# A change to a kernel

A Trainium2 kernel in Tile. Each change is traced through the code before it is run; then its result is given, and at the end why.

## The inputs

From the reference program:

~~~python
D_MODEL = 1024
BATCH = 1
SEQ = 128
DEPTH = 1
DEC_BATCH = 1
DEC_SEQ = 512
PAST_LEN = 256
GRID_W = 64
HEAD_DIM = 64
MIX_A = D_MODEL // 2
MIX_B = D_MODEL // 4
MIX_C = D_MODEL - MIX_A - MIX_B
N_HEADS_A = MIX_A // (2 * HEAD_DIM)
KEY_DIM_B = HEAD_DIM
VAL_DIM_B = HEAD_DIM
N_HEADS_B = MIX_B // VAL_DIM_B
N_HEADS_C = MIX_C // HEAD_DIM
N_KV_C = N_HEADS_C // 2
GQA_GROUP = N_HEADS_C // N_KV_C
D_FF = 4 * D_MODEL
Q_BLOCK = 128
CHUNK = 64
ROPE_THETA = 10000.0
ROPE_AXIS_PAIRS = HEAD_DIM // 4
ALPHA = (2 * DEPTH) ** 0.25
BETA = (8 * DEPTH) ** -0.25
LN_EPS = 1e-6
RMS_EPS = 1e-6
F_MIN = 1e-6
PROJ_SIZES = (MIX_A, MIX_A, MIX_A,
              N_HEADS_B * KEY_DIM_B, N_HEADS_B * KEY_DIM_B,
              N_HEADS_B * KEY_DIM_B,
              N_HEADS_B * VAL_DIM_B, N_HEADS_B * VAL_DIM_B,
              MIX_C, N_KV_C * HEAD_DIM, N_KV_C * HEAD_DIM)
N_IN = sum(PROJ_SIZES)
kernel_name = 'hybrid_diffusion_diffattn_hgrn2_gqa_step'
~~~

## The kernel

This version passes the check below. Parts that the changes do not touch are left out, as marked.

~~~python
import itertools
import math
from contextlib import ExitStack
import numpy as np
import concourse.bass as bass
import concourse.tile as tile
from concourse import mybir
from concourse._compat import with_exitstack
F32 = mybir.dt.float32
F32R = mybir.dt.float32r
U8 = mybir.dt.uint8
AF = mybir.ActivationFunctionType
ALU = mybir.AluOpType
AX = mybir.AxisListType
PSUM = bass.MemoryType.PSUM
P = 128
D = 1024
NK = D // P
NTOK = 640
NT = NTOK // P
# ... lines 21 to 24 left out
HD = 64
NHA = 4
NHB = 4
DFF = 4 * D
NF = DFF // P
HALF = NTOK // 2
ALPHA = 2.0 ** 0.25
# ... lines 32 to 38 left out
CH = 64
# ... lines 40 to 44 left out
NWS = 5
NWR = 2
WPOS = (0, 1, 3, 5)
COL_QA, COL_KA, COL_VA = 0, 512, 1024
COL_QB, COL_FF, COL_FB, COL_IB = 1536, 1792, 2048, 2304
COL_C = 2816
# ... lines 51 to 53 left out
def hybrid_layer_kernel(ctx: ExitStack, tc: tile.TileContext, T):
    nc = tc.nc
    V, A, G, PE = nc.vector, nc.scalar, nc.gpsimd, nc.tensor
    A.preload_act_table_set("natural_log_exp_and_others")
    const = ctx.enter_context(tc.tile_pool(name="const", bufs=1))
    right = ctx.enter_context(ExitStack())
    wp = right.enter_context(tc.tile_pool(name="wp", bufs=NWS, side="right"))
# ... lines 61 to 63 left out
    ident = ctile("ident", [P, P])
    sel = ctile("sel", [P, 2 * P], F32R)
    grows = ctile("grows", [P, D], F32R)
    eps = ctile("eps", [P, 1])
# ... lines 68 to 72 left out
    def split(hi, lo, src):
        A.copy(hi, src)
        V.tensor_tensor(lo, src, f32(hi), op=ALU.subtract)
    def wslots(name, src, cols, kper, row0=0, nslot=None, swap=False, pool=wp):
        n = sum(w for _, w in cols)
        nslot = nslot or NK // kper
        out = []
        for s in range(nslot):
            raw = pool.tile([P, kper * n], F32, tag="wr", name=f"{name}_r{s}", bufs=NWR)
            lo = pool.tile([P, kper * n], F32R, tag="wl", name=f"{name}_l{s}", bufs=NWS)
            hi = pool.tile([P, kper * n], F32R, tag="wh", name=f"{name}_h{s}", bufs=NWS)
            lv = lo.rearrange("p (k n) -> p k n", n=n)
            rv = raw.rearrange("p (k n) -> p k n", n=n)
            off = 0
            r0 = row0 + s * kper * P
            for c0, w in cols:
                nc.sync.dma_start(
                    rv[:, :, off : off + w],
                    src[r0 : r0 + kper * P, c0 : c0 + w].rearrange("(k p) n -> p k n", p=P),
                )
                off += w
            hv = hi.rearrange("p (k n) -> p k n", n=n)
            if swap:
                for k in range(kper):
                    h_, l_ = (v[:, k, 0:256].rearrange("p (h d c) -> p d h c", d=2, h=2) for v in (hv, lv))
                    split(h_, l_, rv[:, k, 0:256].rearrange("p (d h c) -> p d h c", d=2, h=2))
                if n > 256:
                    split(hv[:, :, 256:n], lv[:, :, 256:n], rv[:, :, 256:n])
            else:
                split(hi, lo, raw)
            for k in range(kper):
                out.append((hv[:, k, :], lv[:, k, :]))
        return out
    def mm3(ps, s, m, start, stop):
        PE.matmul(ps, s[0], m[0], start=start, stop=False)
        PE.matmul(ps, s[0], m[1], start=False, stop=False)
        PE.matmul(ps, s[1], m[0], start=False, stop=stop)
# ... lines 110 to 112 left out
    def ada_rows(r, ps, parts, bias=None):
# ... lines 114 to 137 left out
    NXT, NMISC, NADA = 1, 1, 1
    pp = startps.enter_context(tc.tile_pool(name="startps", bufs=1, space=PSUM, reuse_waits="tile"))
    with ExitStack() as sctx:
        sp = sctx.enter_context(tc.tile_pool(name="startsb", bufs=1, reuse_waits="tile"))
# ... lines 142 to 164 left out
        def ada_load(j):
            parts = []
            for s in range(2):
                raw = sp.tile([P, 4, 2, P], F32, tag="adar0", name=f"adaw{j}_{s}", bufs=12)
# ... lines 169 to 187 left out
        acc = [pp.tile([P, 512], F32, tag=f"acc{i}", name=f"acc{i}") for i in range(5)]
# ... lines 189 to 199 left out
        with tc.manual_schedule(engines={mybir.EngineType.PE}):
            for j in range(NK):
# ... lines 202 to 227 left out
                pm = pp.tile([P, 512], F32, tag="misc", name=f"psm{j}", bufs=NMISC)
# ... lines 229 to 243 left out
    p1 = big.enter_context(tc.tile_pool(name="p1", bufs=1, reuse_waits="tile"))
# ... lines 245 to 255 left out
    for i, kind in enumerate("bbq"):
        dst = b_tile(i) if kind == "b" else p1t("u4", [P, NTOK], name="b_q0")
        for sl, ps in ((slice(0, 384), acc[i][:, 0:384]), (slice(384, NTOK), acc[3 + i // 2][:, i % 2 * 256 : i % 2 * 256 + 256])):
# ... lines 259 to 267 left out
    pps = big.enter_context(tc.tile_pool(name="p1ps", bufs=2, space=PSUM, reuse_waits="tile"))
# ... lines 269 to 323 left out
        A.activation(t, t, AF.Exp, scale=-1.0)
        A.activation(t, t, AF.Ln, bias=one)
        A.activation(t, t, AF.Exp, scale=-1.0)
# ... lines 327 to 338 left out
        ps = ps_mm(f"ps{name}{a}")
# ... lines 340 to 354 left out
        V.tensor_tensor(q, q, t, op=ALU.mult)
    def tok_gemm(name, c0, dst, eng):
        wk = wslots(f"w{name}", T["w_in"], ((c0, 256),), 4)
# ... lines 358 to 372 left out
    for st in sts:
# ... lines 374 to 378 left out
    def b_scores(h):
# ... lines 380 to 382 left out
        src = bq[h // 2][(h % 2) * HD : (h % 2 + 1) * HD, :]
# ... lines 384 to 388 left out
        st = sts[h % 2]
# ... lines 390 to 399 left out
        V.tensor_tensor(qhat, qhat, q, op=ALU.mult)
        khts = []
        for p0, npair in GROUPS:
# ... lines 403 to 414 left out
            pt = ps_o(f"pskht{h}{p0}")
# ... lines 416 to 420 left out
            def blocks(dst, kt, qt, w, first, rows_=slice(0, P)):
                for i in range(n // w):
                    o = i * w % P
                    tc_ = slice(i * w, (i + 1) * w)
                    c0 = i * w // P * CH + i * w % CH
# ... lines 426 to 466 left out
    def b_state(h, parts):
        hc, att, qhat, dec, st, stn, khts = parts
# ... lines 469 to 488 left out
    def b_out(h, parts):
        hc, att, qhat, dec, st, stn, khts = parts
# ... lines 491 to 493 left out
        with tc.manual_schedule(engines={mybir.EngineType.PE}):
# ... lines 495 to 503 left out
    def b_final():
# ... lines 505 to 507 left out
        g1 = gb.rearrange("p t v -> p (t v)")
# ... lines 509 to 512 left out
        A.activation(ss, ss, AF.Ln, scale=1.0 / HD, bias=eps)
        A.activation(ss, ss, AF.Exp, scale=-0.5)
# ... lines 515 to 518 left out
        V.tensor_tensor(sq, sq, g1, op=ALU.mult)
        V.tensor_tensor(o1, o1, sq, op=ALU.mult)
        for i in range(2):
            pt = ps_s(f"psbt{i}")
# ... lines 523 to 534 left out
        V.tensor_tensor(dst, dst, tmp, op=ALU.add)
# ... lines 536 to 543 left out
        g.src = (ck, cv)
# ... lines 545 to 549 left out
        for dst, src in zip((g.ck, g.cv), g.src):
# ... lines 551 to 564 left out
        for lo, n, srcs in ((0, NLAT, [z[:, g.kcol : g.kcol + P] for z in g.z[1:]]),
                            (NLAT, NPAST, [g.ck[:, 0, :], g.ck[:, 1, :]])):
# ... lines 567 to 573 left out
    def queries(g, pairs):
        if not hasattr(g, "q"):
            g.q = {}
        for j, (col, ms) in enumerate(pairs):
# ... lines 578 to 580 left out
            for hf, (tag, m) in enumerate(ms):
                qd = p1t(g.qtags[tag], [P, NLAT], F32R, name=f"q{g.name}{tag}")
                ql = p1t(g.ltags[tag], [P, NLAT], F32R, name=f"ql{g.name}{tag}")
                src = pq[hf * HD : (hf + 1) * HD, :]
# ... lines 585 to 601 left out
        ps = ps_s(f"pss{name}")
        qs = slice((t - 1) * P, t * P)
        for lo, n in ((0, 512), (512, 256)):
# ... lines 605 to 611 left out
    def transpose_p(pr, name):
        tags = ("u4", "u5", "a_vh", "a_vl") if name[0] == "C" else ("u4", "u5")
        pT = p1t(tags[next(pt_count) % len(tags)], [P, NKC, P], name=f"pT{name}")
        for s in range(2):
            pt = ps_o(f"pst{name}{s}")
            for c in range(3):
                PE.transpose(pt[:, c * P : (c + 1) * P], pr[:, (3 * s + c) * P : (3 * s + c + 1) * P], ident)
            dst = pT[:, 3 * s : 3 * s + 3, :].rearrange("p c t -> p (c t)")
            if s:
                V.tensor_copy(dst, pt[:, 0:384])
            else:
                A.copy(dst, pt[:, 0:384])
        return pT
    def av(po, g, pT, c0, n):
        for c in range(NKC):
            PE.matmul(po, pT[:, c, :], vals(g, c, c0, n), start=(c == 0), stop=(c == NKC - 1))
    pt_count = itertools.count()
    p_count = itertools.count()
    def a_gemm(h):
# ... lines 631 to 633 left out
        wk = wslots(f"wa{h}", T["w_in"], [(c + h * P, P) for c in (COL_QA, COL_KA, COL_VA)], 2)
        def tile_(t):
            ps = ps_mm(f"psA{h}{t}")
            for k in range(NK):
                mm3(ps[:, 0:384], xcols(k, t * P, P), wk[k], k == 0, k == NK - 1)
            if t == 0:
                z = z_tile(g, t)
                A.copy(z[:, 0:384], ps[:, 0:384])
                nc.gpsimd.dma_start(T["new_a_k"][:, h * P : (h + 1) * P], z[:, P : 2 * P])
                nc.gpsimd.dma_start(T["new_a_v"][:, h * P : (h + 1) * P], z[:, 2 * P : 3 * P])
            else:
                z = z_tile(g, t)
                rope(z[:, 0:256], ps[:, 0:256], z[:, 256:512], t - 1, 4)
                A.copy(z[:, 256:384], ps[:, 256:384])
            g.z.append(z)
        g.tiles = [lambda t=t: tile_(t) for t in range(NT)]
# ... lines 650 to 653 left out
    def a_norm(g, h):
        A.activation(g.ss, g.ss, AF.Ln, scale=1.0 / P, bias=epsA)
        A.activation(g.ss, g.ss, AF.Exp, scale=-0.5)
        for lo, hi in ((0, 1), (1, NT)):
            po = ps_o(f"psao{h}{lo}")
            for t in range(lo, hi):
                V.tensor_scalar(g.o[:, t, :], g.o[:, t, :], g.ss[:, t : t + 1], None, op0=ALU.mult)
                PE.transpose(po[:, (t - lo) * P : (t - lo + 1) * P], g.o[:, t, :], ident)
            A.mul(mixed[:, blk[h], lo * P : hi * P], po[:, 0 : (hi - lo) * P], subc)
    def a_ctx(g, h):
        ps = ps_s(f"pscs{h}").rearrange("p (m k) -> p m k", m=2)
        for m in range(2):
            r = slice(m * HD, (m + 1) * HD)
# ... lines 667 to 671 left out
        for m in range(2):
            A.activation(pr[:, m * P : (m + 1) * P], ps[:, m, 0:P], AF.Exp, bias=nm[:, m : m + 1],
                         accum_out=sm[:, m : m + 1])
        V.reciprocal(sm, sm)
        V.tensor_tensor(sm, sm, cvec, op=ALU.mult)
        V.tensor_scalar(pr[:, P : 2 * P], pr[:, P : 2 * P], sm[:, 1:2], None, op0=ALU.mult)
        V.scalar_tensor_tensor(pr[:, 0:P], pr[:, 0:P], sm[:, 0:1], pr[:, P : 2 * P], op0=ALU.mult, op1=ALU.add)
        pt = ps_o(f"psct{h}")
        PE.transpose(pt[:, 0:P], pr[:, 0:P], ident)
        A.copy(pr[:, 2 * P : 3 * P], pt[:, 0:P])
# ... lines 682 to 685 left out
    def a_prep(g, h):
        queries(g, [(0, ((2 * (h % 2), 0), (2 * (h % 2) + 1, 1)))])
        keys(g)
        g.o = p1t(("ao", "ao2")[h % 2], [P, NT, P], name=f"ao{h}")
        g.ss = p1t("ass", [P, NT], bufs=2, name=f"ass{h}")
        g.rs = {}
    def a_unit(g, h, t):
        nm = f"A{h}{t}"
        def s1():
# ... lines 695 to 699 left out
            V.scalar_tensor_tensor(pr[0], pr[1], rs[:, 2:3], pr[0], op0=ALU.mult, op1=ALU.add)
            g.rs[t] = rs
            return pr[0]
        def s3(pT):
# ... lines 704 to 707 left out
            if t == NT - 1:
                a_norm(g, h)
        return s1, s3, nm
    def pipeline(units, pre, post):
        prs, pts = {}, {}
        for n in range(len(units) + 2):
            for f in pre.get(n, ()):
                f()
            if n < len(units):
                prs[n] = units[n][0]()
            m = n - 1
            if 0 <= m < len(units):
                pts[m] = transpose_p(prs.pop(m), units[m][2])
            m = n - 2
            if 0 <= m < len(units):
                units[m][1](pts.pop(m))
            for f in post.get(n, ()):
                f()
    def c_gemm():
# ... lines 727 to 729 left out
        wk = wslots("wc", T["w_in"], ((COL_C, 512),), 2)
        def tile_(t):
            ps = ps_mm(f"psC{t}")
            for k in range(NK):
                mm3(ps, xcols(k, t * P, P), wk[k], k == 0, k == NK - 1)
# ... lines 735 to 737 left out
            V.tensor_reduce(ss, sq.rearrange("p (g v) -> p g v", v=HD), axis=AX.X, op=ALU.add)
            A.activation(ss, ss, AF.Ln, scale=1.0 / HD, bias=eps)
            A.activation(ss, ss, AF.Exp, scale=-0.5)
# ... lines 741 to 749 left out
            for lo, n, gg in ((0, 4, qng), (256, 2, kng)):
                zz = zn[:, lo : lo + n * HD].rearrange("p (g v) -> p g v", v=HD)
                V.tensor_tensor(zz, zz, gg.rearrange("p (o v) -> p o v", o=1).to_broadcast([P, n, HD]), op=ALU.mult)
            if t == 0:
                A.copy(z[:, 384:512], ps[:, 384:512])
                nc.gpsimd.dma_start(T["new_c_k"], z[:, 256:384])
                nc.gpsimd.dma_start(T["new_c_v"], z[:, 384:512])
            else:
                rt = p1t("tmp", [P, GMAX], bufs=3, name=f"rt{t}")
                rope(z[:, 0:384], zn, rt, t - 1, 6)
                A.copy(z[:, 384:512], ps[:, 384:512])
            g.z.append(z)
        g.tiles = [lambda t=t: tile_(t) for t in range(NT)]
        return g
    def c_ctx(g):
        ps = ps_s("psccs").rearrange("p (n k) -> p n k", n=2)
        for j in range(4):
            n = j // 2
            r = slice(n * HD, (n + 1) * HD)
# ... lines 769 to 773 left out
        for j in range(4):
            A.activation(pr[:, j * P : (j + 1) * P], ps[:, j // 2, (j % 2) * P : (j % 2 + 1) * P], AF.Exp, bias=nm[:, j : j + 1],
# ... lines 776 to 779 left out
        pt = ps_o("pscct")
        for j in range(4):
            PE.transpose(pt[:, j * P : (j + 1) * P], pr[:, j * P : (j + 1) * P], ident)
        A.copy(pr, pt)
        po = ps_o("pscco")
        for j in range(4):
            v0 = g.vcol + (j // 2) * HD
            r = slice(j % 2 * HD, (j % 2 + 1) * HD)
            PE.matmul(po[r, j // 2 * P : (j // 2 + 1) * P], g.z[0][:, v0 : v0 + HD], pr[:, j * P : (j + 1) * P],
                      start=True, stop=True)
        A.copy(mixed[:, 6:8, 0:P], po[:, 0:256].rearrange("p (i n) -> p i n", i=2))
    def c_ctx_qk(g):
# ... lines 792 to 794 left out
        for i, c in enumerate((0, P, 256)):
            PE.transpose(pc[:, i * P : (i + 1) * P], g.z[0][:, c : c + P], ident)
        A.copy(g.cqk[:, 2, :], pc[:, 256:384])
        A.mul(g.cqk[0:HD, 0, :], pc[0:HD, 0:P], QSCALE)
        A.mul(g.cqk[0:HD, 1, :], pc[HD:P, 0:P], QSCALE)
        A.mul(cq[HD:P, 0, :], pc[0:HD, P : 2 * P], QSCALE)
        A.mul(cq[HD:P, 1, :], pc[HD:P, P : 2 * P], QSCALE)
# ... lines 802 to 805 left out
    def c_unit(g, t, j):
        nm = f"C{t}{j}"
        def s1():
# ... lines 809 to 813 left out
        def s3(pT):
# ... lines 815 to 820 left out
            for c in range(NKC):
                v = vals(g, c, n * HD, HD)
                for r, w in ((slice(0, HD), g.pT), (slice(HD, P), pT)):
                    PE.matmul(g.po[r, n * P : (n + 1) * P], v, w[:, c, :], start=(c == 0), stop=(c == NKC - 1))
            if j == 3:
                A.copy(mixed[:, 6:8, t * P : (t + 1) * P], g.po[:, 0:256].rearrange("p (i n) -> p i n", i=2))
        return s1, s3, nm
    brow = const.tile([P, 2 * P], F32, tag="brow", name="brow")
    G.memset(brow, 0.0)
    def ada_part(c0, ps, r, bias=None):
        parts = []
        for s, tag in enumerate(("wh", "wl")):
            raw = wp.tile([P, 4, 256], F32, tag=tag, name=f"wad{c0}_{s}", bufs=NWS)
            nc.sync.dma_start(raw, T["w_ada"][s * 512 : (s + 1) * 512, c0 : c0 + 256].rearrange("(k p) n -> p k n", p=P))
            parts += [raw[:, k, :] for k in range(4)]
        ada_rows(r, ps, parts, bias)
    def ada_cols(c0, dst, k0, bias, r):
        pm = ps_mm(f"psada{c0}")
        ada_part(c0, pm, r)
        pm = pm[:, 256:260]
        for i in range(2):
            PE.matmul(pm[:, 2 * i : 2 * i + 2], r[:, i * P : (i + 1) * P], selc, start=True, stop=True)
        for i in range(2):
            V.tensor_scalar(dst[:, k0 + i, :], pm[:, 2 * i : 2 * i + 2], colc[:, bias + k0 + i : bias + k0 + i + 1], None, op0=ALU.add)
    def gate_part(c0, getps, r, i, parts=None, ps=None):
        for p in (0, 16):
            nc.gpsimd.dma_start(brow[p : p + 2, :], T["b_ada"][:, c0 : c0 + 256].to_broadcast([2, 256]))
        if parts is None:
            ada_part(c0, getps(f"psadag{c0}"), r, brow)
        else:
            ada_rows(r, ps, parts, brow)
        g = grows[:, i * 256 : (i + 1) * 256]
        A.copy(g, r)
        V.scalar_tensor_tensor(g, f32(g), lows, r, op0=ALU.mult, op1=ALU.add)
    gr, parts, tok, wks = {}, {}, {}, {}
    def scores(h):
        parts[h] = b_scores(h)
    def load(name):
        if name == "q1":
            wks[name] = wslots("wq1", T["w_in"], ((COL_QB + P, P),), 8)
        elif name == "fb2":
            wks[name] = wslots("wfb2", T["w_in"], ((COL_FF + P, P), (COL_FB + P, P)), 4, swap=True)
        elif name == "ib":
            tok[name] = tok_gemm("ib", COL_IB, ib, A.copy)
        elif name == "gb":
            tok[name] = tok_gemm("gb", COL_IB + 256, gb, A.copy)
        else:
            gr[0] = a_gemm(0)
    def start(h):
        gr[h] = a_gemm(h) if h < NHA else c_gemm()
    def tiles(h, *ts):
        for t in ts:
# ... lines 873 to 886 left out
    def ada(i, tag):
        r = p1t(tag, [P, 2 * P], name=f"ada{i}")
        if i < 8:
            c, dst, bias = ((3, sh2, 21), (4, sc2, 29))[i // 4]
            ada_cols(c * D + i % 4 * 256, dst, i % 4 * 2, bias, r)
        else:
            gate_part(2 * D + i % 4 * 256, ps_mm, r, i % 4)
    gates(0)
    load("ib")
# ... lines 896 to 899 left out
    load("fb2")
# ... lines 901 to 907 left out
    load("q1")
    b_state(0, parts[0])
    gates(2)
    scores(1)
    load("gb")
# ... lines 913 to 916 left out
    b_out(0, parts[0])
    tok["gb"](4)
    b_state(1, parts[1])
# ... lines 920 to 923 left out
    b_out(1, parts[1])
# ... lines 925 to 928 left out
    load("a0")
# ... lines 930 to 934 left out
    b_state(2, parts[2])
# ... lines 936 to 939 left out
    b_state(3, parts[3])
    lam_()
    gr[0].tiles[4]()
    b_out(2, parts[2])
    prep(0)
    prep_ctx(0)
    nu = NT - 1
    units = [None] * (NHA * nu + 4 * nu)
    pre, post = {}, {}
    for h in range(NHA):
        for t in range(1, NT):
            n = h * nu + t - 1
            pre.setdefault(n, []).append(lambda n=n, h=h, t=t: units.__setitem__(n, a_unit(gr[h], h, t)))
    def put(n, *fs):
        post.setdefault(n, []).extend(fs)
    put(0, lambda: b_out(3, parts[3]))
# ... lines 956 to 973 left out
    put(8, lambda: start(3))
    put(8, lambda: tiles(3, 0))
    put(8, lambda: tiles(3, 1))
    put(9, lambda: tiles(3, 2))
    put(9, lambda: tiles(3, 3))
    put(10, lambda: tiles(3, 4))
    put(10, lambda: prep(3))
    put(10, lambda: prep_ctx(3))
    put(13, lambda: start(4))
    put(13, lambda: tiles(4, 0))
    put(13, lambda: tiles(4, 1))
    put(13, lambda: tiles(4, 2))
    put(13, lambda: tiles(4, 3))
    put(13, lambda: tiles(4, 4))
    put(14, lambda: prep(4))
    put(16, lambda: queries(gr[NHA], [(P, ((2, 1), (3, 1)))]))
    put(18, lambda: prep_ctx(4))
    put(19, lambda: ada(11, "b_k0"))
    put(20, lambda: ada(8, "b_k0"))
    for t in range(1, NT):
        for j in range(4):
            n = NHA * nu + (t - 1) * 4 + j
            pre.setdefault(n, []).append(lambda n=n, t=t, j=j: units.__setitem__(n, c_unit(gr[NHA], t, j)))
    pipeline(units, pre, post)
    a2 = ctile("a2", [P, NK, 2])
    b2 = ctile("b2", [P, NK, 2])
    for v in range(2):
        V.tensor_tensor(a2[:, :, v], sc2[:, :, v], colc[:, 0:8], op=ALU.mult)
        V.tensor_tensor(b2[:, :, v], sc2[:, :, v], colc[:, 8:16], op=ALU.mult)
# ... lines 1003 to 1012 stand in the diff
            split(mparts[lo][0][:, k], mparts[lo][1][:, k], mixed[:, blk[k], lo : lo + n])
    def mcols(k, t):
        h, l = mparts[0 if t < 3 else 384]
        c = t % 3 * P
        return (h[:, k, c : c + P], l[:, k, c : c + P])
    big.close()
    xnp = ctx.enter_context(tc.tile_pool(name="xnp", bufs=1, reuse_waits="tile"))
    xn = xnp.tile([P, NT, D], F32, tag="xn", name="xn")
# ... lines 1021 to 1027 stand in the diff
    psums = ctx.enter_context(ExitStack())
    fps = [psums.enter_context(tc.tile_pool(name="outps", bufs=8, space=PSUM, reuse_waits="tile"))]
# ... lines 1030 to 1049 stand in the diff
        return out
    def small(tag, shape, name, bufs=2):
        return rowp.tile(shape, F32, tag=tag, name=name, bufs=bufs)
    def residual(t, n, ps, grow, alpha):
        sl = slice(n * 512, (n + 1) * 512)
        g = grow[1 if t == 0 else 0]
        tmp = small("t2k", [P, 512], f"rt{alpha}{t}{n}", 3)
        V.tensor_tensor(tmp, ps, g, op=ALU.mult)
        if alpha is None:
            V.tensor_tensor(xn[:, t, sl], xn[:, t, sl], tmp, op=ALU.add)
        else:
            V.scalar_tensor_tensor(xn[:, t, sl], xn[:, t, sl], alpha, tmp, op0=ALU.mult, op1=ALU.add)
    stats = {}
    def half_stats(t, n, tagn):
        if n == 0:
            stats[t] = rowp.tile([P, 2, 6], F32, tag=f"bs{t}", name=f"bs{tagn}{t}")
        V.bn_stats(stats[t][:, n, :], xn[:, t, n * 512 : (n + 1) * 512])
    def mean_rstd(t, tagn):
        mv = small("mv", [P, 3], f"mv{tagn}{t}")
        V.bn_aggr(mv[:, 0:2], stats[t])
        A.activation(mv[:, 1:2], mv[:, 1:2], AF.Ln, bias=eps)
# ... lines 1071 to 1131 stand in the diff
            r = get(f"{nm}{q}")
# ... lines 1133 to 1296 stand in the diff
    l1 = [[hp.tile([P, NTOK], F32, tag=f"hid{NF - 8 + 2 * i + q}", name=f"{nm}{q}")[:, 0:512] for q in range(2)]
          for i, nm in enumerate(("ln1_g", "ln1_b"))]
    def alpha_rows():
        for i, nm in enumerate(("ln1_g", "ln1_b")):
            for q in range(2):
                nc.gpsimd.dma_start(l1[i][q], T[nm][:, q * 512 : (q + 1) * 512].to_broadcast([P, 512]))
                A.mul(l1[i][q], l1[i][q], ALPHA)
        for t in range(NT):
            for q in range(2):
                sl = slice(q * 512, (q + 1) * 512)
                V.tensor_tensor(xn[:, t, sl], xn[:, t, sl], l1[0][q], op=ALU.mult)
                V.tensor_tensor(xn[:, t, sl], xn[:, t, sl], l1[1][q], op=ALU.add)
        for i in range(NF - 8, NF - 4):
# ... lines 1310 to 1319 stand in the diff
                nc.sync.dma_start(raw, T["w_ff2"][i * P : (i + 2) * P, n * 512 : (n + 1) * 512].rearrange("(k p) n -> p k n", p=P))
                wk = [ep.tile([P, 2, 512], F32R, tag=f"w{p}{w % NWS}", name=f"wg{n}_{i}{p}") for p in "hl"]
                split(*wk, raw)
            if n == 0 and i in parked:
                nc.sync.dma_start(hid[i], parked[i])
            g = next(gs)
            hh, hl = (ep.tile([P, NTOK], F32R, tag=f"g{p}{g % 8}", name=f"g{p}{n}{i}") for p in "hl")
            split(hh, hl, hid[i])
            if n == 0 and m == 9:
                alpha_rows()
            wall.append([p[:, i % 2] for p in wk])
            hall.append((hh, hl))
            if m < last:
# ... lines 1333 to 1339 stand in the diff
        for t in range(NT):
            ts_ = slice(t * P, (t + 1) * P)
            for m in range(last, NF):
                mm3(acc[t], (hall[m][0][:, ts_], hall[m][1][:, ts_]), wall[m], False, m == NF - 1)
            residual(t, n, acc[t], g2r, None)
            half_stats(t, n, "b")
            if n == 1:
                nmu, rstd = mean_rstd(t, "b")
                for q in range(2):
                    sl = slice(q * 512, (q + 1) * 512)
                    V.scalar_tensor_tensor(xn[:, t, sl], xn[:, t, sl], nmu, l2[0][q], op0=ALU.add, op1=ALU.mult)
                for q in range(2):
                    sl = slice(q * 512, (q + 1) * 512)
                    V.scalar_tensor_tensor(xn[:, t, sl], xn[:, t, sl], rstd, l2[1][q], op0=ALU.mult, op1=ALU.add)
                    dst = T["y_prompt"] if t == 0 else T["y_sample"][(t - 1) * P : t * P, :]
                    nc.sync.dma_start(dst[:, sl], xn[:, t, sl])
_SHAPES = {
    "x_prompt": (128, 1024), "x_sample": (512, 1024),
    "cache_a_k": (256, 512), "cache_a_v": (256, 512), "cache_c_k": (256, 128), "cache_c_v": (256, 128),
    "state_b_fwd": (4, 64, 64), "state_b_bwd": (4, 64, 64), "c": (8, 128), "c_ctx": (8, 128),
    "w_ada": (1024, 6144), "b_ada": (1, 6144), "w_in": (1024, 3328), "w_out": (1024, 1024),
    "lam_q1": (1, 64), "lam_k1": (1, 64), "lam_q2": (1, 64), "lam_k2": (1, 64), "subln_g": (1, 128),
    "lb_logits_fwd": (4, 64), "lb_logits_bwd": (4, 64), "gnorm_g": (1, 64), "qnorm_g": (1, 64),
    "knorm_g": (1, 64), "ln1_g": (1, 1024), "ln1_b": (1, 1024), "ln2_g": (1, 1024), "ln2_b": (1, 1024),
    "w_ff1": (1024, 4096), "w_ff2": (4096, 1024),
}
_OUTS = [
    ("y_prompt", (128, 1024), (1, 128, 1024)), ("y_sample", (512, 1024), (1, 512, 1024)),
    ("new_a_k", (128, 512), (1, 1, 128, 4, 2, 64)), ("new_a_v", (128, 512), (1, 1, 128, 4, 128)),
    ("new_c_k", (128, 128), (1, 1, 128, 2, 64)), ("new_c_v", (128, 128), (1, 1, 128, 2, 64)),
    ("new_state_fwd", (4, 64, 64), (1, 1, 4, 64, 64)), ("new_state_bwd", (4, 64, 64), (1, 1, 4, 64, 64)),
]
def _constants():
# ... lines 1373 to 1387 left out
    scanm = np.ones((P, NTOK), f)
# ... lines 1389 to 1391 left out
def kernel(**inputs):
# ... lines 1393 to 1396 left out
    def add(name, a):
# ... lines 1398 to 1400 left out
    for name, shape in _SHAPES.items():
        add(name, np.asarray(inputs[name]).reshape(shape))
    add("b_ada8", np.asarray(inputs["b_ada"]).reshape(48, 128))
    add("ln1_g8", np.asarray(inputs["ln1_g"]).reshape(8, 128))
    add("ln1_b8", np.asarray(inputs["ln1_b"]).reshape(8, 128))
    for name, a in _constants().items():
        add(name, a)
    for name, shape, _ in _OUTS:
# ... lines 1409 to 1412 left out
    return tuple(r.results[0][f"out_{name}"].reshape(full) for name, _, full in _OUTS)
~~~

## The check

Each version is built for the chip and then run in the instruction-level simulator with its race detector on. The run must end, and the outputs must be finite and agree with the reference within bounds. A version can fail by a data race, a semaphore race, a deadlock, NaN or inf, wrong values, a read of memory that it has not written, or a refusal by the build. The simulator fills memory that was never written with NaN and refuses most reads of bytes that still belong to an earlier tile. Tile gives a tile its slot at its first write; tiles of one tag take their slots in the order in which the code first writes them, while other ready work may be reordered; a deadlock over slots is found when the kernel is built.

## Change 1, to the kernel above

~~~diff
--- before.py
+++ after.py
@@ -1003,10 +1003,14 @@
     V.tensor_tensor(b2, b2, sh2, op=ALU.add)
     right.close()
     out = ExitStack()
-    wop = out.enter_context(tc.tile_pool(name="wop", bufs=NWS, side="right", reuse_waits="tile"))
-    mparts = {}
+    wop = out.enter_context(tc.tile_pool(name="wop", bufs=1, side="right", reuse_waits="tile"))
+    wo_raw = wop.tile([P, 2, 1024], F32, tag="wr", name="wo_raw")
+    for i in (3, 0, 1, 2, 4):
+        wop.tile([P, 2, 1024], F32R, tag=f"w{i}", name=f"wo_{i}")
+    mparts, mpool = {}, {}
     for i, (lo, n) in enumerate(((384, 256), (0, 384))):
         mp = out.enter_context(tc.tile_pool(name=f"mxp{i}", bufs=1, side="right", reuse_waits="tile"))
+        mpool[lo] = mp
         mparts[lo] = [mp.tile([P, NK, n], F32R, tag=f"mx{p}", name=f"mx{p}{lo}") for p in "hl"]
     for lo, n in ((0, 384), (384, 256)):
         for k in range(NK):
@@ -1021,7 +1025,7 @@
     for t in range(NT):
         nc.gpsimd.dma_start(xn[:, t, :], T["x_prompt"] if t == 0 else T["x_sample"][(t - 1) * P : t * P, :])
     rowp = ctx.enter_context(tc.tile_pool(name="rowp", bufs=1, reuse_waits="tile"))
-    stp = ctx.enter_context(tc.tile_pool(name="stp", bufs=2, reuse_waits="tile"))
+    stp = ctx.enter_context(tc.tile_pool(name="stp", bufs=1, reuse_waits="tile"))
     dram = ctx.enter_context(tc.tile_pool(name="hdram", bufs=1, space=bass.MemoryType.DRAM))
     stens = ctx.enter_context(ExitStack())
     sps = stens.enter_context(tc.tile_pool(name="stens", bufs=1, reuse_waits="tile"))
@@ -1030,20 +1034,17 @@
     def ps_f(name):
         return fps[0].tile([P, 512], F32, tag="f", name=name)
     sums = {}
-    def parts(pool, *names):
+    def parts(*names):
         for n in names:
-            sums[n] = [pool.tile([P, 4, HALF], F32R, tag=f"{n}{p}", name=f"{n}{p}") for p in "hl"]
-    parts(sps, "a11", "a12", "s2", "s1", "a22")
-    rawp = ExitStack()
-    raws = rawp.enter_context(tc.tile_pool(name="quads", bufs=1, reuse_waits="tile"))
-    raws = {(i, j): raws.tile([P, 4, HALF], F32, tag=f"q{i}{j}", name=f"q{i}{j}") for i in range(2) for j in range(2)}
-    def st_tile(name):
-        return stp.tile([P, 2, NTOK], F32, tag="st", name=name)
-    def gate_rows(name, n):
+            t = sps.tile([P, 2, 4, HALF], F32R, tag=n, name=n)
+            sums[n] = [t[:, 0], t[:, 1]]
+    rawp = stens.enter_context(tc.tile_pool(name="quads", bufs=1, reuse_waits="tile"))
+    raws = {(i, j): rawp.tile([P, 4, HALF], F32, tag=f"q{i}{j}", name=f"q{i}{j}") for j in range(2) for i in range(2)}
+    def gate_rows(name, n, pss=None):
         out = []
         for v in range(2):
             row = rowp.tile([P, 512], F32, tag=f"row{v}", name=f"{name}{n}{v}")
-            pm = ps_f(f"psab{name}{n}{v}")
+            pm = pss[v] if pss else ps_f(f"psab{name}{n}{v}")
             PE.matmul(pm, sel[:, v * P : (v + 1) * P], grows[:, n * 512 : (n + 1) * 512], start=True, stop=True)
             A.copy(row, pm)
             out.append(row)
@@ -1071,61 +1072,140 @@
         A.activation(mv[:, 1:2], mv[:, 1:2], AF.Exp, scale=-0.5)
         V.tensor_scalar(mv[:, 2:3], mv[:, 0:1], -1.0, None, op0=ALU.mult)
         return mv[:, 2:3], mv[:, 1:2]
-    def normalize(t):
-        nmu, rstd = mean_rstd(t, "a")
-        V.tensor_tensor(nmu, nmu, rstd, op=ALU.mult)
-        A.activation(xn[:, t, :], xn[:, t, :], AF.Identity, scale=rstd, bias=nmu)
-    def to_h2(t):
-        v = 1 if t == 0 else 0
-        parts = ((0, 64, 0, 256), (64, 64, 1, 0)) if t == 2 else ((0, P, t // 3, t * P - t // 3 * HALF),)
+    def norm_stats(t):
+        mv = small("mv", [P, 3], f"mva{t}")
+        V.bn_aggr(mv[:, 0:2], stats[t])
+        V.tensor_scalar(mv[:, 2:3], mv[:, 0:1], -1.0, None, op0=ALU.mult)
+        return mv
+    def normalize(t, mv):
+        A.activation(mv[:, 1:2], mv[:, 1:2], AF.Ln, bias=eps)
+        A.activation(mv[:, 1:2], mv[:, 1:2], AF.Exp, scale=-0.5)
+        A.mul(mv[:, 2:3], mv[:, 2:3], mv[:, 1:2])
+        A.activation(xn[:, t, :], xn[:, t, :], AF.Identity, scale=mv[:, 1:2], bias=mv[:, 2:3])
+    pst = {}
+    def turn(t):
         for q in range(2):
-            pt = ps_f(f"psh{t}{q}")
+            pst[t, q] = ps_f(f"psh{t}{q}")
             for k in range(4):
                 kk = q * 4 + k
-                PE.transpose(pt[:, k * P : (k + 1) * P], xn[:, t, kk * P : (kk + 1) * P], ident)
+                PE.transpose(pst[t, q][:, k * P : (k + 1) * P], xn[:, t, kk * P : (kk + 1) * P], ident)
+    def h2(t, q):
+        v = 1 if t == 0 else 0
+        spans = ((0, 64, 0, 256), (64, 64, 1, 0)) if t == 2 else ((0, P, t // 3, t * P - t // 3 * HALF),)
+        for o, n, th, c0 in spans:
             for k in range(4):
                 kk = q * 4 + k
-                for o, n, th, c0 in parts:
-                    A.activation(raws[th, q][:, k, c0 : c0 + n], pt[:, k * P + o : k * P + o + n], AF.Identity,
-                                 scale=a2[:, kk, v : v + 1], bias=b2[:, kk, v : v + 1])
-    def split_sum(n, src, cols=slice(0, HALF)):
-        split(sums[n][0][:, :, cols], sums[n][1][:, :, cols], src[:, :, cols])
-    def first_sums(s1, s2, *span):
-        c = slice(*span)
-        V.tensor_tensor(s1[:, :, c], raws[1, 0][:, :, c], raws[1, 1][:, :, c], op=ALU.add)
-        V.tensor_tensor(s2[:, :, c], s1[:, :, c], raws[0, 0][:, :, c], op=ALU.subtract)
-        split_sum("s2", s2, c)
-        split_sum("s1", s1, c)
-        split_sum("a22", raws[1, 1], c)
-    def last_sums(s2):
-        s3 = st_tile("s3r").rearrange("p a b -> p (a b)").rearrange("p (k n) -> p k n", n=HALF)
-        V.tensor_tensor(s3, raws[0, 0], raws[1, 0], op=ALU.subtract)
-        V.tensor_tensor(s2, raws[0, 1], s2, op=ALU.subtract)
-        rawp.close()
-        parts(stens.enter_context(tc.tile_pool(name="stens2", bufs=1, reuse_waits="tile")), "s3", "s4")
-        split_sum("s3", s3)
-        split_sum("s4", s2)
-    for n in range(2):
-        g1r = gate_rows("g1", n)
-        wk = wslots(f"wo{n}", T["w_out"], ((n * 512, 512),), 2, pool=wop)
-        for t in range(NT):
-            ps = ps_f(f"pswo{n}{t}")
-            for k in range(NK):
-                mm3(ps, mcols(k, t), wk[k], k == 0, k == NK - 1)
-            residual(t, n, ps, g1r, ALPHA)
-            half_stats(t, n, "a")
-            if n == 1:
-                normalize(t)
-                if 0 < t < 4:
-                    to_h2(t - 1)
-                if t == 3:
-                    split_sum("a11", raws[0, 0])
-                    split_sum("a12", raws[0, 1])
+                dst, src = raws[th, q][:, k, c0 : c0 + n], pst[t, q][:, k * P + o : k * P + o + n]
+                if q:
+                    V.tensor_scalar(dst, src, a2[:, kk, v : v + 1], b2[:, kk, v : v + 1], op0=ALU.mult, op1=ALU.add)
+                else:
+                    A.activation(dst, src, AF.Identity, scale=a2[:, kk, v : v + 1], bias=b2[:, kk, v : v + 1])
+    def split_sum(n, src, lo=0, hi=HALF):
+        split(sums[n][0][:, :, lo:hi], sums[n][1][:, :, lo:hi], src[:, :, lo:hi])
+    NU = NF // 2
+    U = {}
+    class Unit:
+        pass
+    def load(u, pool, tag):
+        g = U[u] = Unit()
+        g.w = {}
+        g.r = pool.tile([P, 2, 4, 2, P], F32, tag=tag, name=f"wf_r{u}")
+        for i in range(2):
+            nc.sync.dma_start(
+                g.r[:, i].rearrange("p k c n -> p k (c n)"),
+                T["w_ff1"][i * 512 : (i + 1) * 512, u * 256 : (u + 1) * 256].rearrange("(k p) n -> p k n", p=P),
+            )
+    def b_sums(u, pool, tag):
+        g = U[u]
+        r = g.r
+        g.t = t = pool.tile([P, 4, 4, P], F32, tag=tag, name=f"wf_t{u}")
+        V.tensor_tensor(t[:, 0:2], r[:, :, :, 1, :], r[:, 0].rearrange("p k c n -> p c k n"), op=ALU.subtract)
+        V.tensor_tensor(t[:, 2], r[:, 1, :, 1, :], t[:, 0], op=ALU.subtract)
+        V.tensor_tensor(t[:, 3], r[:, 1, :, 0, :], t[:, 2], op=ALU.subtract)
+    f12, f3 = [None] * 2, [None] * 2
+    def take(u, what, lo=None, hi=None):
+        g, o = U[u], u % 2
+        names, off, src = {
+            1: (("b11",), 0, lambda: g.r[:, 0:1, :, 0, :]),
+            2: (("b21", "b22"), 2, lambda: g.r[:, 1].rearrange("p k c n -> p c k n")),
+            3: (("t1", "t3", "t2", "t4"), 0, lambda: g.t),
+        }[what]
+        lo, hi = lo or 0, hi or len(names)
+        if what == 3:
+            h, l = f3[o][0][:, lo:hi], f3[o][1][:, lo:hi]
+        else:
+            n = len(names)
+            h, l = f12[o][:, off + lo : off + hi], f12[o][:, off + n + lo : off + n + hi]
+        split(h, l, src()[:, lo:hi])
+        for i in range(lo, hi):
+            g.w[names[i]] = (h[:, i - lo], l[:, i - lo])
+    def wo_weights(n):
+        out = []
+        for s in range(4):
+            i = n * 4 + s
+            w = wop.tile([P, 2, 1024], F32R, tag=f"w{i % NWS}", name=f"wo{n}_{s}")
+            raw = wo_raw[:, i % 2]
+            nc.sync.dma_start(raw.rearrange("p (k n) -> p k n", n=512),
+                              T["w_out"][s * 256 : (s + 1) * 256, n * 512 : (n + 1) * 512].rearrange("(k p) n -> p k n", p=P))
+            split(w[:, 0], w[:, 1], raw)
+            out += [(w[:, 0, k * 512 : (k + 1) * 512], w[:, 1, k * 512 : (k + 1) * 512]) for k in range(2)]
+        return out
+    def wo_gemm(t, n, wk):
+        ps = ps_f(f"pswo{n}{t}")
+        for k in range(NK):
+            mm3(ps, mcols(k, t), wk[k], k == 0, k == NK - 1)
+        return ps
+    g1r = gate_rows("g1", 0)
+    wk = wo_weights(0)
+    for t in range(NT):
+        ps = wo_gemm(t, 0, wk)
+        residual(t, 0, ps, g1r, ALPHA)
+        half_stats(t, 0, "a")
+        if t == 0:
+            load(0, sps, "a22")
+            load(1, sps, "s1")
+        if t == 2:
+            b_sums(0, sps, "s2")
+        if t == 3:
+            b_sums(1, stp, "st")
+    region = ctx.enter_context(ExitStack())
+    region.enter_context(tc.manual_schedule(engines={mybir.EngineType.PE, mybir.EngineType.Activation, mybir.EngineType.DVE}))
+    wk = wo_weights(1)
+    parts("a11", "a12")
+    mvs = {}
+    for t in range(NT):
+        ps = wo_gemm(t, 1, wk)
+        if t == 0:
+            g1r = gate_rows("g1", 1)
+        if 0 < t < 4:
+            turn(t - 1)
+        residual(t, 1, ps, g1r, ALPHA)
+        half_stats(t, 1, "a")
+        mvs[t] = norm_stats(t)
+        if t == 4:
+            break
+        if t > 0:
+            h2(t - 1, 0)
+            h2(t - 1, 1)
+        normalize(t, mvs[t])
+        if t == 1:
+            f3[0] = [wop.tile([P, 4, 4, P], F32R, tag=tag, name=f"wf3{p}0") for p, tag in (("h", "wr"), ("l", "w3"))]
+            take(0, 3)
+        if t == 2:
+            f12 = [mpool[0].tile([P, 6, 4, P], F32R, tag=f"mx{p}", name=f"wf12{p}") for p in "hl"]
+            split_sum("a11", raws[0, 0], 0, 256)
+            split_sum("a12", raws[0, 1], 0, 256)
+        if t == 3:
+            split_sum("a12", raws[0, 1], 256)
+            split_sum("a11", raws[0, 0], 256)
+            take(0, 1)
+            take(0, 2, 0, 1)
     psums.close()
-    out.close()
     fps[0] = psums.enter_context(tc.tile_pool(name="ffps", bufs=2, space=PSUM, reuse_waits="tile"))
-    mid = ExitStack()
-    fw = mid.enter_context(tc.tile_pool(name="fw", bufs=1, side="right", reuse_waits="tile"))
+    for b in "xyzf":
+        fps[0].tile([P, 512], F32, tag=b, name=f"ps_{b}")
+    f3[1] = [mpool[384].tile([P, 4, 4, P], F32R, tag=f"mx{p}", name=f"wf3{p}1") for p in "hl"]
+    kept = wop.tile([P, 6, HALF], F32, tag="w4", name="kept")
     def l_rows(nm, get):
         out = []
         for q in range(2):
@@ -1133,164 +1213,209 @@
             nc.gpsimd.dma_start(r, T[nm][:, q * 512 : (q + 1) * 512].to_broadcast([P, 512]))
             out.append(r)
         return out
-    for tag, n in (("fr0", 16), ("f1h0", 4), ("f1l0", 4), ("f1h1", 4), ("f1l1", 4), ("f2h0", 8), ("f2l0", 8),
-                   ("f3h0", 16), ("f3l0", 16), ("fr1", 16), ("ft", 16), ("f2h1", 8), ("f2l1", 8), ("f3h1", 16), ("f3l1", 16), ("pad", 6)):
-        fw.tile([P, n * P], F32, tag=tag, name=f"{tag}_")
-    NU = NF // 2
     hid = {}
-    def weights(u):
-        o = u % 2
-        r = fw.tile([P, 2, 4, 2, P], F32, tag=f"fr{o}", name=f"wf_r{u}")
-        for i in range(2):
-            nc.sync.dma_start(
-                r[:, i].rearrange("p k c n -> p k (c n)"),
-                T["w_ff1"][i * 512 : (i + 1) * 512, u * 256 : (u + 1) * 256].rearrange("(k p) n -> p k n", p=P),
-            )
-        w = {}
-        def take(tag, names, src):
-            hi, lo = (fw.tile([P, len(names), 4, P], F32R, tag=f"{tag}{p}{o}", name=f"w{tag}{p}{u}") for p in "hl")
-            split(hi, lo, src)
-            w.update((n, (hi[:, i], lo[:, i])) for i, n in enumerate(names))
-        def rows_():
-            take("f1", ("b11",), r[:, 0:1, :, 0, :])
-            take("f2", ("b21", "b22"), r[:, 1].rearrange("p k c n -> p c k n"))
-        def sums_():
-            t = fw.tile([P, 4, 4, P], F32, tag="ft", name=f"wf_t{u}")
-            V.tensor_tensor(t[:, 0:2], r[:, :, :, 1, :], r[:, 0].rearrange("p k c n -> p c k n"), op=ALU.subtract)
-            V.tensor_tensor(t[:, 2], r[:, 1, :, 1, :], t[:, 0], op=ALU.subtract)
-            V.tensor_tensor(t[:, 3], r[:, 1, :, 0, :], t[:, 2], op=ALU.subtract)
-            take("f3", ("t1", "t3", "t2", "t4"), t)
-        return w, rows_, sums_
-    class Unit:
-        pass
-    units = {}
-    def unit(u, w):
-        g = Unit()
-        g.w = w
-        g.ps = {b: fps[0].tile([P, 512], F32, tag=b, name=f"ps{b}{u}") for b in "xyz"}
-        return g
+    def banks(u):
+        U[u].ps = {b: fps[0].tile([P, 512], F32, tag=b, name=f"ps{b}{u}") for b in "xyz"}
     def prod(u, b, sn, wn, start):
-        g = units[u]
-        ps = g.ps[b][:, 0:HALF]
+        ps = U[u].ps[b][:, 0:HALF]
         sh, sl = sums[sn]
-        wh, wl = g.w[wn]
+        wh, wl = U[u].w[wn]
         for k in range(4):
             for i, (a_, b_) in enumerate(((wh, sh), (wh, sl), (wl, sh))):
                 PE.matmul(ps, a_[:, k, :], b_[:, k, :], start=start and k == 0 and i == 0, stop=k == 3 and i == 2,
                           skip_group_check=True)
     def keep(u, i):
-        t = fw.tile([P, HALF], F32, tag="fs", name=f"hs{u}{i}", bufs=4)
-        A.copy(t, units[u].ps["x"][:, 0:HALF])
-        return t
+        t = kept[:, (3 * u + i - 1) % 6, :]
+        A.copy(t, U[u].ps["x"][:, 0:HALF])
+        setattr(U[u], f"s{i}", t)
     def relu2(v, src, on_act):
         if on_act:
             A.activation(v, src, AF.Relu)
             A.activation(v, v, AF.Square)
         else:
             V.scalar_tensor_tensor(v, src, 0.0, src, op0=ALU.max, op1=ALU.mult)
-    def out_sum(u, b, kept, j, th, on_act):
-        g = units[u]
-        v = g.h[:, j, th * HALF : (th + 1) * HALF]
-        V.tensor_tensor(v, g.ps[b][:, 0:HALF], kept, op=ALU.add)
+    def out_sum(u, b, s, j, th, on_act):
+        g = U[u]
+        v = st[:, u % 2, j, th * HALF : (th + 1) * HALF]
+        V.tensor_tensor(v, g.ps[b][:, 0:HALF], s, op=ALU.add)
         relu2(v, v, on_act)
     def m1(u):
         prod(u, "x", "a11", "b11", True)
-        units[u].s1 = keep(u, 1)
+        keep(u, 1)
     def m2(u):
         prod(u, "y", "a12", "b21", True)
-    def first_out(u):
-        units[u].h = st_tile(f"hid{u}")
-        out_sum(u, "y", units[u].s1, 0, 0, False)
     def m6(u):
         prod(u, "x", "s2", "t2", False)
-        units[u].s2 = keep(u, 2)
     def m5(u):
         prod(u, "z", "s1", "t1", True)
     def m7(u):
         prod(u, "x", "s3", "t3", False)
-        out_sum(u, "z", keep(u, 3), 1, 1, False)
+        keep(u, 3)
     def m4(u):
         prod(u, "x", "a22", "t4", False)
-        relu2(units[u].h[:, 0, HALF:NTOK], units[u].ps["x"][:, 0:HALF], True)
-        store(u, 0)
     def m3(u):
         prod(u, "z", "s4", "b22", False)
-        out_sum(u, "z", units[u].s2, 1, 0, True)
+    def c11(u):
+        out_sum(u, "y", U[u].s1, 0, 0, False)
+    def c22(u):
+        out_sum(u, "z", U[u].s3, 1, 1, False)
+    def c21(u):
+        relu2(st[:, u % 2, 0, HALF:NTOK], U[u].ps["x"][:, 0:HALF], True)
+        store(u, 0)
+    def c12(u):
+        out_sum(u, "z", U[u].s2, 1, 0, True)
         store(u, 1)
     parked = {}
     def store(u, j):
         i = 2 * u + j
-        t = units[u].h[:, j, :]
+        t = st[:, u % 2, j, :]
         if i < NF - 4:
             parked[i] = dram.tile([P, NTOK], F32, tag=f"hd{i}", name=f"hd{i}")
             nc.gpsimd.dma_start(parked[i], t)
         else:
             hid[i] = t
-    def gate2(i):
-        r = fw.tile([P, 2, 4, 2, P], F32, tag=f"fr{i % 2}", name=f"wad2{i}").rearrange("p i k c n -> p i k (c n)")
+    def gate2(i, tag):
+        r = wop.tile([P, 2, 4, 256], F32, tag=tag, name=f"wad2{i}")
         c0 = 5 * D + i * 256
         for h in range(2):
             nc.sync.dma_start(r[:, h], T["w_ada"][h * 512 : (h + 1) * 512, c0 : c0 + 256].rearrange("(k p) n -> p k n", p=P))
-        gate_part(c0, None, small("t2k", [P, 512], f"adar2{i}", 3)[:, 0:256], i, [r[:, h, k] for h in range(2) for k in range(4)],
-                  fps[0].tile([P, 512], F32, tag="f", name=f"psadag2{i}"))
-    s1r, s2r = (st_tile(n).rearrange("p a b -> p (a b)").rearrange("p (k n) -> p k n", n=HALF) for n in ("s1r", "s2r"))
-    with tc.manual_schedule(engines={mybir.EngineType.PE}):
-        w0, rows0, sums0 = weights(0)
-        w1, rows1, sums1 = weights(1)
-        rows0()
-        to_h2(3)
-        units[0], units[1] = unit(0, w0), unit(1, w1)
-        m1(0)
-        rows1()
-        first_sums(s1r, s2r, 0, 192)
-        m1(1)
-        m2(0)
-        to_h2(4)
-        first_sums(s1r, s2r, 192, HALF)
-        sums0()
-        m2(1)
-        last_sums(s2r)
-        first_out(0)
-        m6(0)
-        m5(0)
-        sums1()
-        m7(0)
-        first_out(1)
-        m6(1)
-        m4(0)
-        m3(0)
-        m5(1)
-        m7(1)
-        for u in range(2, NU):
-            w, rows_, sums_ = weights(u)
-            units[u] = unit(u, w)
-            rows_()
-            sums_()
-            m1(u)
+        return lambda: gate_part(c0, None, small("t2k", [P, 512], f"adar2{i}", 3)[:, 0:256], i,
+                                 [r[:, h, k] for h in range(2) for k in range(4)],
+                                 fps[0].tile([P, 512], F32, tag="f", name=f"psadag2{i}"))
+    s1r, s2r, s3r = (wop.tile([P, 4, HALF], F32, tag=f"w{i}", name=f"s{i + 1}r") for i in range(3))
+    def sums12(lo, hi):
+        c = slice(lo, hi)
+        V.tensor_tensor(s1r[:, :, c], raws[1, 0][:, :, c], raws[1, 1][:, :, c], op=ALU.add)
+        V.tensor_tensor(s2r[:, :, c], s1r[:, :, c], raws[0, 0][:, :, c], op=ALU.subtract)
+    banks(0)
+    banks(1)
+    m1(0)
+    turn(3)
+    m2(0)
+    h2(3, 0)
+    take(1, 1)
+    h2(3, 1)
+    normalize(4, mvs[4])
+    m1(1)
+    turn(4)
+    take(1, 2, 0, 1)
+    sums12(0, 192)
+    m2(1)
+    take(1, 3, 2, 3)
+    h2(4, 0)
+    h2(4, 1)
+    parts("s2")
+    split_sum("s2", s2r, 0, 192)
+    sums12(192, HALF)
+    split_sum("s2", s2r, 192)
+    m6(0)
+    keep(0, 2)
+    take(1, 2, 1, 2)
+    parts("s1")
+    split_sum("s1", s1r)
+    m6(1)
+    keep(1, 2)
+    load(2, wop, "w0")
+    m5(0)
+    V.tensor_tensor(s3r, raws[0, 0], raws[1, 0], op=ALU.subtract)
+    sums["s3"] = [rawp.tile([P, 4, HALF], F32R, tag=f"q{i}0", name=f"s3{i}") for i in range(2)]
+    take(1, 3, 0, 2)
+    split_sum("s3", s3r)
+    m5(1)
+    take(1, 3, 3, 4)
+    m7(0)
+    take(0, 2, 1, 2)
+    parts("a22")
+    split_sum("a22", raws[1, 1])
+    m7(1)
+    V.tensor_tensor(s2r, raws[0, 1], s2r, op=ALU.subtract)
+    sums["s4"] = [rawp.tile([P, 4, HALF], F32R, tag=f"q{i}1", name=f"s4{i}") for i in range(2)]
+    st = stp.tile([P, 2, 2, NTOK], F32, tag="st", name="st")
+    c11(0)
+    m4(0)
+    split_sum("s4", s2r)
+    load(3, wop, "w1")
+    c21(0)
+    c22(0)
+    m3(0)
+    take(2, 1)
+    c11(1)
+    c22(1)
+    m4(1)
+    c21(1)
+    c12(0)
+    m3(1)
+    take(2, 2)
+    b_sums(2, wop, "w2")
+    c12(1)
+    take(2, 3)
+    pair0 = {}
+    def first_pair():
+        f = f12[0].rearrange("p a k n -> p a (k n)")
+        gh, gl = (f3[0][i].rearrange("p a k n -> p (a k n)")[:, 0 : 2 * NTOK].rearrange("p (i n) -> p i n", n=NTOK) for i in range(2))
+        pair0.update(w=[f[:, 0:2], f[:, 2:4]], g=[gh, gl])
+    for u in range(2, NU):
+        more = u + 1 < NU
+        gate = None
+        banks(u)
+        if u + 2 < NU:
+            load(u + 2, wop, f"w{u % 2}")
+        elif more:
+            raw0 = wop.tile([P, 2, 512], F32, tag=f"w{u % 2}", name="wg0_0r")
+            nc.sync.dma_start(raw0, T["w_ff2"][(NF - 4) * P : (NF - 2) * P, 0:512].rearrange("(k p) n -> p k n", p=P))
+        m1(u)
+        if u > 2:
+            c22(u - 1)
+        if more:
+            b_sums(u + 1, wop, "w2")
+            take(u + 1, 1)
+        if u > 2:
             m4(u - 1)
+            c21(u - 1)
             m3(u - 1)
-            m2(u)
-            first_out(u)
-            m6(u)
-            m5(u)
-            m7(u)
+            c12(u - 1)
+        if more:
+            take(u + 1, 2)
+        else:
+            first_pair()
+            split(*pair0["w"], raw0)
+        m2(u)
+        c11(u)
+        if more:
+            take(u + 1, 3)
             if 8 <= u < 12:
-                gate2(u - 8)
-        m4(NU - 1)
-        m3(NU - 1)
-    psums.close()
-    mid.close()
+                gate = gate2(u - 8, f"w{(u + 1) % 2}")
+        else:
+            split(*pair0["g"], st[:, 0])
+        m6(u)
+        keep(u, 2)
+        m5(u)
+        m7(u)
+        if gate:
+            gate()
+    acc = [fps[0].tile([P, 512], F32, tag=b, name=f"psy0{t}") for t, b in enumerate("ffxyz")]
+    wall = [[p[:, i] for p in pair0["w"]] for i in range(2)]
+    hall = [[p[:, i] for p in pair0["g"]] for i in range(2)]
+    def first_rows(*ts):
+        for t in ts:
+            for m in range(2):
+                mm3(acc[t], [p[:, t * P : (t + 1) * P] for p in hall[m]], wall[m], m == 0, False)
+    c22(NU - 1)
+    first_rows(0)
+    m4(NU - 1)
+    c21(NU - 1)
+    first_rows(1)
+    m3(NU - 1)
+    c12(NU - 1)
+    first_rows(2, 3, 4)
+    region.close()
+    out.close()
     stens.close()
-    fps[0] = ctx.enter_context(tc.tile_pool(name="endps", bufs=8, space=PSUM, reuse_waits="tile"))
     hp = ctx.enter_context(tc.tile_pool(name="hidp", bufs=1, reuse_waits="tile"))
     ep = ctx.enter_context(tc.tile_pool(name="ep", bufs=1, side="right", reuse_waits="tile"))
-    for o in range(NWR):
-        ep.tile([P, 2, 512], F32, tag=f"wr{o}", name=f"wr_{o}")
-    for o in range(8):
-        for tag, n in ((f"wh{o}", 1024), (f"wl{o}", 1024), (f"gh{2 * o}", NTOK), (f"gl{2 * o}", NTOK),
-                       (f"gh{2 * o + 1}", NTOK), (f"gl{2 * o + 1}", NTOK)):
-            if o < (NWS if tag[0] == "w" else 4):
-                ep.tile([P, n], F32R, tag=tag, name=f"{tag}_")
+    for tag in ("wh2", "wl2", "gh5", "gl5", "wr1", "wh1", "wl1", "gh2", "gl2", "gh3", "gl3", "gh4", "gl4", "wh3", "wl3", "wh4", "wl4",
+                "wr0", "wh0", "wl0", "gh0", "gl0", "gh1", "gl1", "gh6", "gl6", "gh7", "gl7"):
+        ep.tile([P, NTOK] if tag[0] == "g" else [P, 2, 512], F32 if tag[1] == "r" else F32R, tag=tag, name=f"{tag}_")
     order = [NF - 4, NF - 3] + list(range(NF - 4)) + [NF - 2, NF - 1]
     for i in range(NF - 8):
         hid[i] = hp.tile([P, NTOK], F32, tag=f"hid{i}", name=f"hidb{i}")
@@ -1310,10 +1435,15 @@
             hid[i] = hp.tile([P, NTOK], F32, tag=f"hid{i}", name=f"hidb{i}")
     ws, gs = itertools.count(), itertools.count()
     for n in range(2):
-        acc = [ps_f(f"psy{n}{t}") for t in range(NT)]
         last = NF - 8
-        wall, hall = [], []
+        if n:
+            psums.close()
+            fps[0] = ctx.enter_context(tc.tile_pool(name="endps", bufs=8, space=PSUM, reuse_waits="tile"))
+            acc = [ps_f(f"psy{n}{t}") for t in range(NT)]
+            wall, hall = [], []
         for m, i in enumerate(order):
+            if n == 0 and m < 2:
+                continue
             if i % 2 == 0:
                 w = next(ws)
                 raw = ep.tile([P, 2, 512], F32, tag=f"wr{w % NWR}", name=f"wg{n}_{i}r")
@@ -1333,7 +1463,7 @@
                 for t in range(NT):
                     ts_ = slice(t * P, (t + 1) * P)
                     mm3(acc[t], (hh[:, ts_], hl[:, ts_]), wall[m], m == 0, False)
-        g2r = gate_rows("g2", n)
+        g2r = gate_rows("g2", n, [fps[0].tile([P, 512], F32, tag=b, name=f"psabg2{b}") for b in "xy"] if n == 0 else None)
         if n == 1:
             l2 = [l_rows(nm, lambda name, i=i: hp.tile([P, NTOK], F32, tag=f"hid{2 * i + int(name[-1])}", name=name)[:, 0:512])
                   for i, nm in enumerate(("ln2_g", "ln2_b"))]
~~~

### Trace

1. The hunks in order.
 - Hunk 1: `wop` becomes `bufs=1` with tags `wr`, `w0`..`w4`; `mpool` keeps the two `mxp` pools.
 - Hunk 2: `stp` goes to `bufs=1`.
 - Hunk 3: `parts` makes one `[P, 2, 4, HALF]` tile per name; `quads` stays open; `gate_rows` takes given banks.
 - Hunk 4: new `norm_stats`, `normalize`, `turn`, `h2`, `load`, `b_sums`, `take`, `wo_weights`; a manual order over PE, ACT and DVE; `ffps` opens with tags x, y, z, f.
 - Hunk 5: the `fw` tiles go; `banks`, `st`, prologue, unit loop and `first_rows` come in.
 - Hunks 6 and 7: `ffps` lives on into n = 0 of the last GEMM, m < 2 are skipped there, and `g2` uses x and y banks.

2. Space. Old `wop`: 5 × (4 + 4) KiB plus 2 × 4 KiB = 48 KiB. New: six tags of 8 KiB = 48 KiB. `stp`: 2 × 5120 B before, one `[P,2,2,640]` of 10240 B now. `sums`: 2 × 5120 B per name before, 10240 B now. `quads` is unchanged and `stens2` is gone. Reused shapes: `f3` 16·128·4 = 8192 B in `wr`, `w3` and the 8·256·4 = 8192 B `mx` slots; `f12` 24·128·4 = 12288 B in 8·384·4 = 12288 B; `kept` 7680 B in `w4`. No growth.

3. PSUM. `ffps` has four tags × 2 × 2 KiB, which is 8 banks, what the Trainium skill's PSUM page gives. Do `turn(3)` and `turn(4)` block on the two f banks? `turn(3)` takes both, `h2(3, 0)` and `h2(3, 1)` read them, and `turn(4)` is issued after both. Before that, `outps` has 8 slots and an iteration takes three, all read in the same iteration. Closes.

4. Does the fixed order on three engines create a slot cycle? Each tag is listed with the last use of the old tile.
 - `a22`: `U[0].r` is last read by `take(0, 2, 1, 2)`; `parts("a22")` follows.
 - `s1`: `U[1].r` is last read by `take(1, 2, 1, 2)`; `parts("s1")` follows.
 - `s2`: `U[0].t` is last read by `take(0, 3)` at t = 1; `split_sum("s2", …)` is far later.
 - `st`: `U[1].t` is last read by `take(1, 3, 3, 4)`; the new `st` is first written by `c11(0)`.
 - `w0`: wo1_1, then `s1r` until `split_sum("s1", s1r)`, then `load(2, wop, "w0")`.
 - `w1`: `s2r` until `split_sum("s4", s2r)`, then `load(3, wop, "w1")`.
 - `w2`: `s3r`, then `b_sums(2, wop, "w2")`.
 - `w4`: wo1_0 is read up to `wo_gemm(4, 1, wk)`, and `kept` is first written in `m1(0)`.
 - `mv` with 2 buffers: at t = 4 the slot of t = 2 is wanted, and `normalize(2, …)` was already issued.
 Every release lies earlier in the same text order, so no cycle shows.

5. `f12` and `f3[1]` overlay `mxp` tiles still read by the GEMM. `mparts[0]` serves t < 3; the first write to `f12[0]` is `take(0, 1)` at t = 3, after `wo_gemm(3, 1, wk)`. `mparts[384]` serves t = 3 and 4; `take(1, 3, 2, 3)` comes after both.

6. Are all columns of the operands written before the products? `h2` sends t = 0, 1 to columns 0..255 of half 0; t = 2 gives 256..319 of half 0 and 0..63 of half 1; t = 3 gives 64..191; t = 4 gives 192..319. The first a11/a12 splits stand at t = 2 after `h2(1, …)`, the rest at t = 3 after `h2(2, …)`. `sums12(0, 192)` follows `h2(3, 1)`, and `sums12(192, HALF)` follows `h2(4, 1)`. `turn(4)` follows `normalize(4, mvs[4])`. Complete.

7. Weight names. In `take`, b11 uses `f12[o]` indices 0 (high) and 1 (low); b21, b22 use 2, 3 and 4, 5. `lo=0, hi=1` fills 2 and 4; `1, 2` fills 3 and 5. For `f3`, index 2 is t2, so `take(1, 3, 2, 3)` precedes `m6(1)`; `0, 2` gives t1, t3 before `m5(1)` and `m7(1)`; `3, 4` gives t4 before `m4(1)`. `take(0, 2, 1, 2)` gives b22 before `m3(0)`. `U[0]` has all of t from t = 1.

8. The arithmetic. x collects m1 (kept as s1), m6 (s2), m7 (s3), m4. y is m2, z is m5 and then m3. `c11` = y + s1, `c22` = z + s3 before m3, `c12` = z + s2 after m3, `c21` = x after m4. `keep` uses (3u+i−1) % 6: slots 0..2 for even u, 3..5 for odd u; s2 of u is read by `c12(u)` in trip u+1, before trip u+2 writes it. With s4 = a12 − s2 and t4 = b21 − t2 the four sums are the product quadrants.

9. In-place reuse in the prologue. Is `s2r` rewritten before its split? `V.tensor_tensor(s2r, raws[0, 1], s2r, …)` stands after both s2 splits. s3 takes q00 and q10 after `s3r` read them; s4 takes q01 and q11 after the a12 and a22 splits and that subtraction, all issued earlier.

10. Loop trips. u = 2: `load(4)` into w0, since `take(2, 2)` and `b_sums(2)` are done; `take(3, …)` writes f12[1] after `m3(1)`. u = 8: `load(10)` in w0; `U[9].r` in w1 is finished by `take(9, 2)`, then `gate2(0, "w1")` loads it, its matmuls close trip 8, and trip 9 loads unit 11 into w1. u = 11: gate tag w0, then unit 14 at u = 12. The two-deep x, y, z tiles of u reuse those of u−2, whose `c21`, `c11`, `c12` ended in trip u−1 or earlier. `take(u+1, 1)` overwrites b11 of u−1 after `m1(u-1)`; `take(u+1, 2)` and `take(u+1, 3)` follow `m3(u-1)` and `m4(u-1)`.

11. Last trips. u = 14 loads `raw0` into w0, after unit 14's raw. u = 15: `first_pair()` splits it into f12[0][0:4] after `m3(14)` has read b22 of unit 14; the hidden pair goes into f3[0] after `m4(14)`. Is `st[:, 0]` whole? `c22(14)`, `c21(14)`, `c12(14)` all stand earlier in trip 15. Rows NF−4 and NF−3 of `w_ff2` match `order[0:2]`.

12. Final GEMM. acc takes f, f, x, y, z, and `psabg2` takes the other x and y, freed by `c21(15)` and `c11(15)`. `first_rows` starts each bank with m = 0; the n = 0 loop continues at m = 2 with start false, and wall and hall already hold two entries, so index m fits. The last eight m use eight g tags and four of five w tags. The `ep` tag list still names wr0–1, wh/wl0–4 and gh/gl0–7. For n = 1 hid[28] and hid[29] are `st` slices in the still open `stp`.

13. Legality. `h2` on DVE reads one PSUM tensor with two fp32 `[P, 1]` scalars and writes SBUF, and ACT does the other bank; the Trainium skill's PSUM page forbids two engines on one bank and quadrant at once, and the two q use separate tiles. `A.mul` with a `[P, 1]` scale is an ACTIVATE with a pointer scale. Rebound names `load`, `parts`, `st` are called in their new sense only after all earlier callers ran.

14. No fault was found. The riskiest access is `load(3, wop, "w1")` over `s2r` under the fixed order; `split_sum("s4", s2r)` directly before it closes it. What remains open is how the builder treats a manual order over three engines spanning pool changes. The forecast is a pass.

Verdict before the run: it passes the check (chance of passing: 80 in 100).

### Result

The version passed the check. It also gave the right result on a Trainium2 chip.

## Why change 1 passed

A near version deadlocked:

~~~text
DeadlockException: Deadlock detected!
Tile wf_r2_5749 (needed by I-5750, InstDMACopy from kernel.py::1114) is waiting for a slot of tag 'w0' of pool 'wop' (bufs=1); all of that tag's slots are held by s1r_5606.
Tile wf_r3_5838 (needed by I-5839, InstDMACopy from kernel.py::1114) is waiting for a slot of tag 'w1' of pool 'wop' (bufs=1); all of that tag's slots are held by s2r_5607.
Tile s1_5733 (needed by I-5734, InstTensorCopy from kernel.py::74) is waiting for a slot of tag 's1' (without tag= or offset=, a tile's tag is its name) of pool 'stens' (bufs=1); all of that tag's slots are held by wf_r0_5177.
[cut]
~~~

From that version to this one:

~~~diff
--- before.py
+++ after.py
@@ -1163,6 +1163,6 @@
         half_stats(t, 0, "a")
         if t == 0:
-            load(0, sps, "s1")
-            load(1, sps, "a22")
+            load(0, sps, "a22")
+            load(1, sps, "s1")
         if t == 2:
             b_sums(0, sps, "s2")
@@ -1311,4 +1311,5 @@
     m6(0)
     keep(0, 2)
+    take(1, 2, 1, 2)
     parts("s1")
     split_sum("s1", s1r)
@@ -1322,5 +1323,4 @@
     split_sum("s3", s3r)
     m5(1)
-    take(1, 2, 1, 2)
     take(1, 3, 3, 4)
     m7(0)
~~~

The easiest place to break is the `s1` slot. `load(0, sps, "a22")` and `load(1, sps, "s1")` park raw weights in single-buffer slots that `parts("a22")` and `parts("s1")` claim later, while PE, ACT and DVE keep the written order. The old tile's last read must therefore be written before the new tile's first write. Here `take(1, 2, 1, 2)`, the last read of `U[1].r`, stands just before `parts("s1")`. `take(0, 2, 1, 2)`, the last read of `U[0].r`, stands just before `parts("a22")`.

The near version put unit 0 in `s1`. Its `take(0, 2, 1, 2)` is written after `m7(0)`, behind `split_sum("s1", s1r)` in ACT's fixed order. The message names the pair: `s1_5733`, needed by an `InstTensorCopy`, waits for a slot held by `wf_r0_5177`. The waits on `w0` (held by `s1r_5606`) and `w1` (held by `s2r_5607`) follow, since `s1r` is released by the blocked split itself and `s2r` by a split later in that order. Swapping the loads alone would likely leave `s1` waiting on unit 1's raw, because `take(1, 2, 1, 2)` then stood after `m5(1)`; not run.

The rule comes from the code's `manual_schedule` and one-buffer tags, and the message confirms it.

The trace in hindsight. Step 4 decided it: it paired `a22` with `take(0, 2, 1, 2)` and `s1` with `take(1, 2, 1, 2)`, pairs that the near version swaps. Only its `s1` pair fails: its `take(1, 2, 1, 2)` still stands before `parts("a22")`. Step 4 is false in "Each tag is listed": `wr` and `w3`, among others, are missing. These two close: `wo_raw` is last read in `wo_weights(1)`, and wo0_3 in `wo_gemm(4, 0, wk)`, before `f3[0]` is written at t = 1. The other recounted numbers hold: 48 KiB for `wop`, 8 banks, 12288 B for `f12`. Step 14 named `load(3, wop, "w1")` as riskiest; in the near version that wait is only downstream of `s1`. Its doubt about a manual order across pool changes was a guess about the builder; the pass settles it for this version.

To carry over. When a change parks tiles in single-buffer slots under a fixed engine order, check for each slot that the old tile's last read is written before the new tile's first write on those engines.
